# A change to a kernel

A Trainium2 kernel in raw Bass. Each change is traced through the code before it is run; then its result is given, and at the end why.

## The inputs

From the reference program:

~~~python
D_MODEL = 1024
BATCH = 1
SEQ = 256
DEPTH = 2
CTX_LEN = 256
GRID_W = 64
N_EVEN = (DEPTH + 1) // 2
N_ODD = DEPTH // 2
N_MOD = 6
NORM_EPS = 1e-6
D_LRU = D_MODEL // 2
LRU_HEADS = 8
LRU_HEAD_DIM = D_LRU // LRU_HEADS
LRU_CONV_W = 4
LRU_C = 8.0
D_CONV = D_MODEL // 2
CONF_WIDTH = 31
EVEN_IN = 2 * D_LRU + 2 * D_CONV
EVEN_OUT = D_LRU + D_CONV
HEAD_DIM = 128
N_Q_HEADS = D_MODEL // HEAD_DIM
N_KV_HEADS = 2
GQA_GROUP = N_Q_HEADS // N_KV_HEADS
ROT_AXIS_DIM = HEAD_DIM // 2
ROPE_THETA = 10000.0
Q_BLOCK = 128
ODD_IN = (N_Q_HEADS + 2 * N_KV_HEADS) * HEAD_DIM
N_EXPERTS = 16
N_GROUPS = 4
EXPERTS_PER_GROUP = N_EXPERTS // N_GROUPS
TOP_K = 2
D_EXPERT = D_MODEL // 2
kernel_name = 'hybrid_rglru_conformer_gqa_moe_dit'
~~~

The reference program's inputs, by name, type and shape:

~~~text
x: float32 [1, 256, 1024]
c: float32 [1, 1024]
ctx: float32 [1, 256, 1024]
c_ctx: float32 [1024]
ada_w: float32 [2, 1024, 6144]
ada_b: float32 [2, 6144]
norm_mix_g: float32 [2, 1024]
norm_ffn_g: float32 [2, 1024]
ev_w_in: float32 [1, 1024, 2048]
ev_w_out: float32 [1, 1024, 1024]
lru_conv_w: float32 [1, 4, 512]
lru_conv_b: float32 [1, 512]
lru_w_r: float32 [1, 2, 8, 64, 64]
lru_b_r: float32 [1, 2, 8, 64]
lru_w_i: float32 [1, 2, 8, 64, 64]
lru_b_i: float32 [1, 2, 8, 64]
lru_lambda: float32 [1, 2, 512]
cf_dw_w: float32 [1, 31, 512]
cf_dw_b: float32 [1, 512]
cf_ln_g: float32 [1, 512]
cf_ln_b: float32 [1, 512]
at_w_qkv: float32 [1, 1024, 1536]
at_w_out: float32 [1, 1024, 1024]
at_q_norm_g: float32 [1, 128]
at_k_norm_g: float32 [1, 128]
router_w: float32 [1024, 16]
router_bias: float32 [16]
exp_w_gate: float32 [2, 16, 1024, 512]
exp_w_up: float32 [2, 16, 1024, 512]
exp_w_down: float32 [2, 16, 512, 1024]
final_norm_g: float32 [1024]
~~~

## The kernel

This version passes the check below. Parts that the changes do not touch are left out, as marked.

~~~python
from contextlib import ExitStack
import numpy as np
import concourse.bass as bass
from concourse import mybir
F32 = mybir.dt.float32
BF16 = mybir.dt.bfloat16
I32 = mybir.dt.int32
ALU = mybir.AluOpType
ACT = mybir.ActivationFunctionType
AX = mybir.AxisListType.X
P = 128
D = 1024
KD = D // P
CTX, SEQ = 256, 256
TOK = CTX + SEQ
NT = TOK // P
CT = CTX // P
NMOD = 6
# ... lines 19 to 22 left out
JT = DL // P
# ... lines 24 to 26 left out
HEADS, KVH, DH = 8, 2, 128
# ... lines 28 to 31 left out
GMAX = 34
MAXT = TOK // MT
C_C, C_CC, C_MIXG, C_CONVB, C_CONVW = 0, 8, 16, 32, 36
# ... lines 35 to 38 left out
SH1, SC1, G1, SH2, SC2, G2 = range(NMOD)
LAT, CON = 0, 1
# ... lines 41 to 44 left out
PRE_SLOT = [3, 4, 5, 2, 0, 1, 2, 3, 4, 5, 3, 4, 5, 3, 0, 1, 2, 4, 3, 1, 5, 2, 4, 3]
# ... lines 46 to 58 left out
ADA_ROUTING = 3
CONV_FIRST = {2: 2, 5: 2, 8: 2, 11: 2}
CONV_AT = {1: 9, 2: 8, 3: 13, 4: 11, 5: 3, 6: 6, 7: 12, 8: 3, 9: 6, 10: 12, 11: 3, 12: 8, 13: 10, 14: 10}
MID_SLOT = [3, 4, 5, 0, 1, 2, 3, 4, 5, 3, 4]
SETS = 3
TRIOS = E // SETS
assert E == SETS * TRIOS + 1
def build(nc, a):
    assert len(PRE) == len(PRE_SLOT) and RING == 6
    pre_n, mid_n = ([slots.count(i) for i in range(3 * SETS)] for slots in (PRE_SLOT, MID_SLOT))
# ... lines 69 to 71 left out
    with ExitStack() as ctx:
        def sb(name, shape, dt=F32):
            return ctx.enter_context(nc.sbuf_tensor(name, shape, dt))
# ... lines 75 to 81 stand in the diff
        ring = sb("weight_ring", [P, RING, 4096])
        x = sb("x", [P, NT, D])
        hT = sb("hT", [P, KD, TOK])
        arena = sb("arena", [P, 15648])
        ident = sb("ident", [P, P])
# ... lines 87 to 96 left out
        epsc = sb("epsc", [P, 1])
# ... lines 98 to 101 left out
        mods = sb("mods", [P, 2, NMOD * KD, 2])
        a1 = sb("a1", [P, 2, KD, 2])
        wbd = sb("wbd", [P, 2, 2, JT, 64])
# ... lines 105 to 114 left out
        gates2 = sb("gates2", [P, 2, NT])
# ... lines 116 to 118 left out
        slot_tab = sb("slot_tab", [P, GMAX, 2])
        slot_cur = sb("slot_cur", [P, 2])
        ctl = sb("ctl", [P, 3, E], I32)
        att = sb("att", [P, 4, 16])
        qk_ss = sb("qk_ss", [P, 2, 24])
        def reg(off, n):
            return arena[:, off:off + n]
        xn = reg(0, 4096).rearrange("p (t d) -> p t d", t=NT)
# ... lines 127 to 131 left out
        xpad = reg(6400, JT * 2 * XP).rearrange("p (j s n) -> p j s n", j=JT, s=2)
        cat = reg(8480, 4096).rearrange("p (k n) -> p k n", k=KD)
        lru = reg(12576, 3072).rearrange("p (b w n) -> p b w n", b=2, w=3)
# ... lines 135 to 141 stand in the diff
        hrow = reg(0, 4096).rearrange("p (t d) -> p t d", t=NT)
        q = reg(4096, 2048).rearrange("p (t n) -> p t n", t=2)
        kv = reg(6144, 2048).rearrange("p (t n) -> p t n", t=NT)
# ... lines 145 to 154 left out
        xg_in = reg(1536, 512)
        actT = reg(2048, 256).rearrange("p (c n) -> p c n", c=2)
        y_sb = reg(2304, 512)
# ... lines 158 to 163 stand in the diff
        used = [sem(f"chunk_used{i}") for i in range(RING)]
# ... lines 165 to 167 left out
        s_part, s_col, s_red = sem("ada_partials"), sem("ada_transposed"), sem("ada_summed")
        s_mods = sem("mods_ready")
        s_ss = [sem(f"squares{i}") for i in range(5)]
        s_xn = [sem(f"xn_ready{i}") for i in range(2)]
        s_xT = [sem(f"xn_transposed{i}") for i in range(2)]
        s_hTd = [sem(f"hT_even{i}") for i in range(2)]
        s_hTa = [sem(f"hT_odd{i}") for i in range(2)]
# ... lines 175 to 177 left out
        s_kd = sem("decay_exp")
# ... lines 179 to 185 stand in the diff
        s_res = [sem(f"residual_added{l}") for l in range(2)]
        s_h = [sem(f"h_rows_ready{l}") for l in range(2)]
# ... lines 188 to 197 left out
        s_oh = sem("one_hots")
        s_id = sem("ids")
        s_rt = [sem(f"routed{l}") for l in range(2)]
        s_gt = [sem(f"gate_weights{l}") for l in range(2)]
# ... lines 202 to 213 left out
        s_y = [sem(f"tile_out{l}") for l in range(2)]
        s_yo = sem("tile_out_stored")
# ... lines 216 to 223 stand in the diff
        s_s, s_m, s_p, s_on = sem("score_product"), sem("score_max"), sem("prob_exp"), sem("head_out_scaled")
# ... lines 225 to 251 left out
        def toks(l):
# ... lines 253 to 259 stand in the diff
        def mask_b(l):
            n = len(toks(l))
            return rt(l, 0, 32).bitcast(BF16)[:, 0:16 * n].rearrange("p (t e) -> p t e", t=n)
        def oh_slot(l):
            n = len(toks(l))
            if l:
                return rt(l, 64, 512)[:, 0:2 * n * P].rearrange("p (i s) -> p i s", s=P)
            return rt(l, 64, 512).bitcast(BF16)[:, 0:2 * n * P].rearrange("p (i s) -> p i s", s=P)
        def oh_tile(l):
            n = len(toks(l))
            if l:
                return rt(l, 576, 408)[:, 0:2 * n * 3 * GMAX].rearrange("p (i w g) -> p i w g", w=3, g=GMAX)
            return rt(l, 576, 272).bitcast(BF16)[:, 0:2 * n * 2 * GMAX].rearrange("p (i w g) -> p i w g", w=2, g=GMAX)
        def score_sb(l):
# ... lines 274 to 279 stand in the diff
        @block.sync
        def _(sp):
            for i, (kind, l, c) in enumerate(PRE):
                slot = PRE_SLOT[i]
                if PRE_COUNT[i] > 1:
                    sp.wait_ge(used[slot], PRE_COUNT[i] - 1)
                sp.dma_start(wide(slot), chunk_src(kind, l, c)).then_inc(landed[slot], 16)
            def load(l, e, b, m):
                slot = 3 * b + m
                w = [a["exp_w_gate"][l], a["exp_w_up"][l], a["exp_w_down"][l]][m].rearrange("e (k p) n -> e p k n", p=P)
                sp.dma_start(deep(slot) if m == 2 else wide(slot), w[e]).then_inc(landed[slot], 16)
# ... lines 291 to 303 left out
            def experts(l):
# ... lines 305 to 315 left out
                else:
# ... lines 317 to 319 left out
                    sp.wait_ge(s_qkv, NT + 4)
                    load(l, 2, 2, 2)
                    sp.wait_ge(s_pt, 2 * HEADS)
                    sp.wait_ge(s_o, 2 * HEADS)
# ... lines 324 to 327 left out
                        load(l, 1, 1, m)
# ... lines 329 to 334 stand in the diff
                        end = sp.value_load(ctl[0:1, 2, bass.ds(trio * SETS + (b - SETS), 1)], min_val=1, max_val=32)
                        load_expert(l, trio * SETS + b, b, lambda m: expert_done(l, end, m), trio)
                end = sp.value_load(ctl[0:1, 2, E - 1 - SETS:E - SETS], min_val=1, max_val=32)
# ... lines 338 to 340 left out
            count = list(pre_n)
            for (kind, l, c), slot in zip(MID, MID_SLOT):
                if count[slot] == pre_n[slot]:
# ... lines 344 to 350 stand in the diff
            experts(1)
            for i in range(SEQ // P):
                sp.wait_ge(s_fin, i + 1)
                sp.dma_start(a["out"][0, P * i:P * i + P, :], fin[:, i, :]).then_inc(s_out, 16)
            sp.wait_ge(s_out, 16 * SEQ // P)
        @block.tensor
        def _(pe):
            mm = nc.tensor.matmul
            tr = nc.tensor.transpose
# ... lines 360 to 365 left out
            state = {"chunk": 0, "ada": 0}
# ... lines 367 to 391 left out
            def ada_columns(bank=7):
                n = state["ada"] - 1
                pe.wait_ge(s_part, n + 1)
                if n:
                    pe.wait_ge(s_red, n)
# ... lines 397 to 422 stand in the diff
                if j == 0:
                    slots[part] = early_chunk("in", 0, IN_CHUNK[part])
                slot = slots[part]
                if m >= 4:
                    before, jb = STEPS[m - 4]
# ... lines 428 to 434 stand in the diff
                if m - 1 in ADA_AFTER:
                    ada_columns()
# ... lines 437 to 441 left out
                if m in UNIT_AT:
# ... lines 443 to 449 left out
                    for g in range(2):
                        for hf in (0, 64):
# ... lines 452 to 465 stand in the diff
                    slot = early_chunk("out0", 0, c) if first else next_chunk()
# ... lines 467 to 515 left out
            def router(l):
                n = len(toks(l))
                def logits(i0, i1, count):
# ... lines 519 to 524 left out
                    pe.wait_ge(s_rpe[l], count)
                    pe.wait_ge(s_red, state["ada"])
# ... lines 527 to 530 left out
                rows_transpose(l, n - 1)
# ... lines 532 to 537 stand in the diff
                   skip_group_check=True)
# ... lines 539 to 548 left out
                pe.wait_ge(s_oh, l + 1)
                for i in range(2 * n):
                    last = mm(ps[:, 4, 0:(2 + l) * GMAX], oh_slot(l)[:, i, :], oh_tile(l)[:, i, :, :].rearrange("p w g -> p (w g)"),
                              start=(i == 0), stop=(i == 2 * n - 1))
# ... lines 553 to 560 stand in the diff
                        pe.wait_ge(s_xg0, 16 * l + 16)
                    else:
                        pe.wait_ge(s_xg[l], count + (-1))
# ... lines 564 to 573 left out
            def moe(l):
# ... lines 575 to 578 left out
                if l:
                    pe.wait_ge(s_gt[1], 1)
                    for bank in range(4, 8):
                        half = 512 * (bank % 2)
# ... lines 583 to 585 left out
                def tiles_of(trio, b, first, end):
# ... lines 587 to 589 left out
                    with pe.Fori(first, end) as g:
# ... lines 591 to 598 left out
                        def act_transpose(c):
                            pe.wait_ge(s_ac[l], g * 2 + (c + 1))
                            dst = ps[:, 1, 256 + P * c:256 + P * c + P] if l else ps[:, 3 + 3 * c, 0:P]
# ... lines 602 to 638 left out
                if l:
                    pe.wait_ge(s_y[l], end + 1)
                    pe.wait_ge(s_spr, end + 1)
                    combine_tile()
# ... lines 643 to 666 stand in the diff
                c, i = un // 2, un % 2
                bank = QT_BANK[un]
# ... lines 669 to 679 left out
            pe.wait_ge(s_red, state["ada"])
            for un in range(4):
# ... lines 682 to 684 left out
                for k in range(KD):
                    if un == 2 and k == 3:
                        transpose_heads(0)
# ... lines 688 to 694 stand in the diff
                last.then_inc(s_qkv, 1)
# ... lines 696 to 698 left out
                if un == 1:
                    pe.wait_ge(s_qkve, NT)
                    pe.wait_ge(s_qn, 1)
                    for kh in range(KVH):
# ... lines 703 to 709 stand in the diff
            pe.wait_ge(s_qn, 4)
# ... lines 711 to 750 left out
        def _(dve):
# ... lines 752 to 757 left out
            def link(ins):
                dve.wait_ge(s_dve, mark(ins))
# ... lines 760 to 769 left out
            dve.sem_inc(s_pc, 1)
            def normalise(l, dst=None):
                invert(rstd[:, l, :])
                for t in range(NT):
                    v.tensor_scalar(xn[:, t, :], x[:, t, :], rstd[:, l, t:t + 1], None, ALU.mult).then_inc(s_xn[l], 1)
            def modulate_columns(l):
                for k in range(0, KD, 2):
                    dve.wait_ge(s_xT[l], k + 1)
                    for vv, lo in ((CON, 0), (LAT, CTX)):
# ... lines 779 to 784 stand in the diff
            def sum_columns(count, bank=7):
                for _ in range(count):
                    n = ada[0]
# ... lines 788 to 790 left out
                    v.tensor_reduce(mods[:, l, 4 * c:4 * c + 4, :],
                                    ps[:, bank, :].rearrange("p (i g m) -> p i m g", i=4, g=4)[:, :, 0:2, :], AX,
                                    ALU.add).then_inc(s_red, 1)
            def add_bias(l, c0, c1):
                dve.wait_ge(s_red, ada[0])
# ... lines 796 to 913 left out
            def add_residual(l, tiles, bc_of, after):
                n_t = len(tiles)
                for c in range(2):
                    for i, t in enumerate(tiles):
# ... lines 918 to 922 left out
                        tmp = junk[:, 512 * (m % 2):512 * (m % 2) + 512]
# ... lines 924 to 927 left out
            def moe_norm(l, i, gain, shift):
# ... lines 929 to 933 left out
                v.tensor_tensor(hrow[:, t - CT * l, :], hrow[:, t - CT * l, :], (mb, mb1)[l][shift], ALU.add).then_inc(s_h[l], 1)
            dve.wait_ge(s_fill, 32)
            def after_residual(c, i):
                if c == 0 and i == 0 or 4 * c + i - 1 in ADA_DURING:
                    sum_columns(1)
                if c:
# ... lines 940 to 945 stand in the diff
                w = E * n
# ... lines 947 to 953 stand in the diff
                    b4, e4 = (z.rearrange("p (m i j) -> p m i j", i=4, j=4) for z in (before, equal))
                    vj = src.unsqueeze(2).to_broadcast([P, m, 4, 4])
                    vi = src.unsqueeze(3).to_broadcast([P, m, 4, 4])
# ... lines 957 to 1007 left out
                def choice_gates():
# ... lines 1009 to 1013 left out
                    for c in range(2):
                        link(v.tensor_tensor(e4[:, c, :, :], val3, hl3[:, c, :].unsqueeze(2).to_broadcast([P, n, E]), ALU.is_equal))
# ... lines 1016 to 1022 stand in the diff
                link(v.tensor_tensor(d3, starts, hl.unsqueeze(2).to_broadcast([P, m, GMAX]), ALU.is_le))
# ... lines 1024 to 1036 left out
                link(v.tensor_tensor(oh_slot(l), s_.unsqueeze(2).to_broadcast([P, m, P]),
                                     iota_s[:, :].unsqueeze(1).to_broadcast([P, m, P]), ALU.is_equal))
                dve.sem_inc(s_oh, 1)
# ... lines 1040 to 1046 stand in the diff
                dve.sem_inc(s_rt[l], 1)
                if l:
                    link(v.tensor_scalar(slot_tab[:, :, 0], ids, 0.5, pcol[:, 3:4], ALU.mult, ALU.subtract))
# ... lines 1050 to 1069 stand in the diff
                    dve.wait_ge(s_gu[l], g * 2 + 3)
                    for c in range(2):
                        v.tensor_tensor(act_in[:, P * c:P * c + P], act_sl[:, P * c:P * c + P], ps[:, 2, P * c:P * c + P],
                                        ALU.mult).then_inc(s_ac[l], 1)
                    if l:
# ... lines 1075 to 1081 left out
                        v.tensor_tensor(y_sb, ps[:, 3, :], mb[1][:, 0:512], ALU.mult).then_inc(s_y[l], 1)
                    else:
                        dve.wait_ge(s_at[l], g * 2 + 1)
# ... lines 1085 to 1106 stand in the diff
            route(0)
# ... lines 1108 to 1118 stand in the diff
                if t >= 1:
# ... lines 1120 to 1122 left out
            dve.sem_inc(s_mods, 1)
# ... lines 1124 to 1173 left out
            scale = float(DH) ** -0.5
# ... lines 1175 to 1212 left out
        def _(act):
# ... lines 1214 to 1235 left out
            def squares(row, which, tiles, after=None):
                for i, t in enumerate(tiles):
# ... lines 1238 to 1241 left out
                    at = i if which == 4 else t
# ... lines 1243 to 1250 left out
            ada = [0]
            def ada_read(bank=6):
                n = ada[0]
                slot, count = ADA_AT[n]
                act.wait_ge(used[slot], count)
                if n >= 2:
                    act.wait_ge(s_col, n - 1)
                s.activation(ada_part[:, n % 2, :], ps[:, bank, :], ACT.Copy).then_inc(s_part, 1)
                ada[0] += 1
            for n in range(4):
                ada_read()
            def modulate_columns(l):
                for k in range(1, KD, 2):
                    act.wait_ge(s_xT[l], k + 1)
                    for vv, lo in ((CON, 0), (LAT, CTX)):
# ... lines 1266 to 1271 stand in the diff
            s.activation(lam_t[:, 0, :], lam_t[:, 0, :], ACT.Exp, scale=-1.0).then_inc(s_act, 1)
# ... lines 1273 to 1300 left out
            for m, (part, j) in enumerate(STEPS):
                act.wait_ge(s_in, m + 1)
                bank = ps[:, m % 4, :]
# ... lines 1304 to 1307 left out
                elif part == XA:
# ... lines 1309 to 1311 left out
                    s.activation(u[:, j, :], bank, ACT.Identity, scale=par[:, wc:wc + 1],
                                 bias=par[:, C_CONVB + j:C_CONVB + j + 1]).then_inc(s_xa, 1)
                elif part == GA:
                    act.wait_ge(s_sq1, 2 * j + 2)
                    s.activation(u[:, j, :], bank, ACT.Gelu_apprx_tanh).then_inc(s_ga, 1)
# ... lines 1317 to 1320 left out
                if m in UNIT_AT:
# ... lines 1322 to 1328 stand in the diff
                s.activation(hT[:, j, :], cat[:, JT + j, :], ACT.Square).then_inc(s_sqc, 1)
            ada_read()
            act.wait_ge(s_var, 1)
            rms(ln_r, ps[:, 5, :], 1.0)
            for j in range(JT):
# ... lines 1334 to 1343 stand in the diff
                if l and i:
                    act.wait_ge(s_rp[l], i)
                at = 0 if l else P * i
                s.activation(h_cols[l][:, :, at:at + P].rearrange("p (b k) n -> p b k n", b=2),
                             ps[:, 4:6, :].rearrange("p b (k n) -> p b k n", k=4), ACT.Copy).then_inc(s_h2[l], 1)
# ... lines 1349 to 1364 left out
            def router(l):
                n = len(toks(l))
                for count, (i0, i1) in enumerate(((0, n - 1), (n - 1, n))):
                    if count:
                        rows_columns(l, n - 1)
                        s.activation(att[:, 3, 0:1], epsc[:, 0:1], ACT.Sigmoid)
                    act.wait_ge(s_rp[l], count + 1)
                    s.activation(ada_part[:, 0, P * i0:P * i1], ps[:, 6, P * i0:P * i1], ACT.Copy).then_inc(s_rpe[l], 1)
# ... lines 1373 to 1380 stand in the diff
                def tile_columns(count):
                    act.wait_ge(s_xt[l], count + 1)
                    s.activation(xgT.rearrange("p k n -> p (k n)"), ps[:, 0, :], ACT.Copy).then_inc(s_xgT[l], 1)
                if not l:
                    act.sem_inc(s_yo, 16)
                tile_columns(1)
                with act.Fori(0, total) as g:
# ... lines 1388 to 1390 left out
                    if not l:
                        act.wait_ge(s_y[0], g + 2)
                        rows = y_dram.rearrange("(g s) (h n) -> g h s n", s=MT, h=2)
                        for hf in range(2):
# ... lines 1395 to 1423 stand in the diff
            s.activation(sq_big[:, 0:1024].rearrange("p (t n) -> p t n", t=NT), kv[:, :, 0:KVH * DH], ACT.Square).then_inc(s_sq, 1)
            act.wait_ge(s_qss, 1)
            rms(qk_ss[:, 0, 0:8], qk_ss[:, 0, 0:8], DH)
            def query_columns(un):
                c, i = un // 2, un % 2
                act.wait_ge(s_qkT, 2 + un + 1)
                s.activation(qT[:, 4 * c:4 * c + 4, P * i:P * i + P], ps[:, QT_BANK[un], :].rearrange("p (h n) -> p h n", h=4),
                             ACT.Copy).then_inc(s_qkTe, 1)
# ... lines 1432 to 1439 left out
            scale = float(DH) ** -0.5
            def prob_exp(n):
# ... lines 1442 to 1444 left out
                s.activation(prob[:, n % 2, :], ps[:, SCORE_BANK[n % 3], :], ACT.Exp, scale=scale, bias=att[:, 0, n:n + 1],
                             accum_out=att[:, 1, n:n + 1]).then_inc(s_p, 1)
            def prob_columns(n):
# ... lines 1448 to 1450 left out
                s.activation(pT[:, n % 2, :, :], ps[:, 2 + n % 2, :].rearrange("p (k n) -> p k n", k=NT),
                             ACT.Copy).then_inc(s_pte, 1)
# ... lines 1453 to 1455 left out
            query_rms(1)
# ... lines 1457 to 1463 stand in the diff
            query_rms(2)
# ... lines 1465 to 1486 left out
        def _(pool):
            g = nc.gpsimd
            step = [0]
            def link(ins):
                step[0] += 1
                ins.then_inc(s_pool, 1)
                pool.wait_ge(s_pool, step[0])
# ... lines 1494 to 1530 left out
            g.dma_start(rbias[:, :], a["router_bias"].unsqueeze(0).to_broadcast([P, E])).then_inc(s_aux, 16)
            g.dma_start(qg[:, :], a["at_q_norm_g"].to_broadcast([P, DH])).then_inc(s_aux, 16)
            g.dma_start(kg[:, :], a["at_k_norm_g"].to_broadcast([P, DH])).then_inc(s_aux, 16)
# ... lines 1534 to 1538 left out
                            x[:, :, :]).then_inc(s_fill, 16)
# ... lines 1540 to 1546 stand in the diff
            row_in(mb[1], mod_dram[0][LAT, 0], s_g1)
# ... lines 1548 to 1552 left out
            def moe(l):
                tiles = toks(l)
                n = len(tiles)
                for i, t in enumerate(tiles):
                    pool.wait_ge(s_h[l], i + 1)
                    g.dma_start(h_dram[l][P * i:P * i + P, :], hrow[:, t - CT * l, :]).then_inc(s_hst[l], 16)
# ... lines 1559 to 1564 stand in the diff
                for k, dst, ready in ((0, xg, s_xg0), (1, xg_in, s_xgs[l])):
                    g.indirect_dma_start(dst, None, halves, bass.IndirectOffsetOnAxis(gidx[:, k:k + 1], 0)).then_inc(ready, 16)
                total = pool.value_load(ctl[0:1, 2, E - 1:E], min_val=E, max_val=32)
                if l:
                    pool.wait_ge(s_gt[1], 1)
                    g.dma_start(fing, a["final_norm_g"].unsqueeze(0).to_broadcast([P, D])).then_inc(s_aux, 16)
# ... lines 1571 to 1574 left out
                with pool.Fori(0, total + 0) as k:
# ... lines 1576 to 1585 left out
                    pool.sem_inc(s_pool, 1)
                    start()
                pool.wait_ge(s_xgs[l], total * 16 + 16)
                pool.sem_inc(s_pool, 1)
            def expert_rows():
                total = pool.value_load(ctl[0:1, 2, E - 1:E], min_val=E, max_val=32)
                pool.wait_ge(s_yo, total * 32 + 16)
                pool.sem_inc(s_pool, 1)
                for i in range(NT):
# ... lines 1595 to 1609 stand in the diff
            row_in(mb1[3], mod_dram[1][1], s_nr)
# ... lines 1611 to 1613 left out
QT_BANK = (2, 3, 3, 3)
ADA_AT = ([(PRE_SLOT[i], PRE_COUNT[i]) for i, (kind, _, _) in enumerate(PRE) if kind == "ada"] +
# ... lines 1616 to 1621 left out
def rope_table():
    grid_w, half = 64, 64
# ... lines 1624 to 1643 left out
~~~

## The check

Each version is built for the chip and then run in the instruction-level simulator with its race detector on. The run must end, and the outputs must be finite and agree with the reference within bounds. A version can fail by a data race, a semaphore race, a deadlock, NaN or inf, wrong values, a read of memory that it has not written, or a refusal by the build. The simulator fills memory that was never written with NaN and refuses most reads of bytes that still belong to an earlier tile.

## Change 1, to the kernel above

~~~diff
--- before.py
+++ after.py
@@ -75,7 +75,7 @@
         def sem(name):
             return ctx.enter_context(nc.semaphore(name))
         h_dram = [nc.dram_tensor(f"h_rows{l}", [(TOK, SEQ)[l], D], F32, kind="Internal").ap() for l in range(2)]
-        mod_dram = [nc.dram_tensor("mod_rows0", [2, 3, D], F32, kind="Internal").ap(),
+        mod_dram = [nc.dram_tensor("mod_rows0", [2, 4, D], F32, kind="Internal").ap(),
                     nc.dram_tensor("mod_rows1", [4, D], F32, kind="Internal").ap()]
         y_dram = nc.dram_tensor("y_rows", [32 * MT, D], F32, kind="Internal").ap()
         ps = ctx.enter_context(nc.psum_tensor("ps", [P, 8, 512], F32))
@@ -135,7 +135,8 @@
         prow = reg(8480, 3 * P).rearrange("p (i n) -> p i n", i=3)
         mb = [reg(12576, D), reg(13600, D), reg(4096, D), reg(5120, D), reg(6144, D), reg(7168, D)]
         junk = reg(14624, 1024)
-        mod_rows = [reg(1536, 2 * P)[0:24, :], junk[0:32, 0:P]]
+        mod_rows = [reg(1536, 2 * P)[0:24, :], junk[0:8, 0:2 * P], junk[0:32, 0:P]]
+        g2_diff, g2_lat, g2_mat = reg(12576, 512), reg(13088, 512), reg(13600, 512)
         mb1 = [mb[0], mb[1], x[:, 0, :], x[:, 1, :]]
         h_cols = [hT, mb[1].rearrange("p (k n) -> p k n", k=KD)]
         sq_row = [reg(3072, 1024), ada_part.rearrange("p b n -> p (b n)")]
@@ -158,6 +159,7 @@
         yg = reg(4096, 8192).rearrange("p (c t d) -> p c t d", c=2, t=NT)
         fin = reg(4096, 2048).rearrange("p (t d) -> p t d", t=2)
         fing = reg(12576, D)
+        oh_wide = wbd.rearrange("p g d j o -> p (g d j o)").rearrange("p (i s) -> p i s", i=2 * NT)
         after_lru = wbd.rearrange("p g d j o -> p (g d j o)")
         iota_tok, spread = after_lru[:, 0:SEQ], after_lru[:, SEQ:2 * SEQ]
         landed = [sem(f"chunk_landed{i}") for i in range(3 * SETS)]
@@ -179,7 +181,7 @@
         s_cvd = sem("conv_vector")
         s_mean, s_xc, s_sqc, s_var, s_nrm, s_cat = (sem("ln_mean"), sem("ln_centred"), sem("ln_squares"), sem("ln_var"),
                                                     sem("ln_scaled"), sem("mix_ready"))
-        s_bcm, s_bc = sem("broadcast_product"), sem("broadcast_ready")
+        s_wide, s_cg, s_g2m = sem("slots_widened"), sem("slot_columns_read"), sem("gate_matrix")
         s_modT, s_mrow = sem("mods_transposed"), sem("mod_rows_read")
         s_mst, s_g1, s_nr, s_g2 = sem("mod_rows_stored"), sem("mixer_gate_in"), sem("norm_rows_in"), sem("moe_gate_in")
         s_op = [sem(f"out_product{l}") for l in range(2)]
@@ -216,8 +218,6 @@
         s_yg = [sem(f"expert_rows_in{t}") for t in range(NT)]
         s_cur, s_spr, s_cb = sem("slot_column"), sem("spread_matrix"), sem("tile_combined")
         s_x2 = sem("moe_added")
-        s_xp = sem("moe_added_pool")
-        s_yw, s_yt = sem("first_choice_weighted"), sem("choices_summed")
         s_qkv, s_qkve, s_sq, s_qn = sem("qkv_product"), sem("qkv_read"), sem("qk_squares"), sem("qk_roped")
         s_qss = sem("qk_sums")
         s_qkT, s_qkTe = sem("qk_transposed"), sem("qk_columns")
@@ -253,7 +253,6 @@
             return list(range(NT)) if l == 0 else list(range(CT, NT))
         def cond_of(t):
             return CON if t < CT else LAT
-        BC = [(CON, 0), (LAT, 1)]
         RT = (8192, 2048)
         def rt(l, off, n):
             return reg(RT[l] + off, n)
@@ -274,6 +273,8 @@
             return rt(l, (848, 984)[l], 64)[:, 0:E * len(toks(l))]
         def logit_sb(l):
             return rt(l, (912, 1048)[l], 64)[:, 0:E * len(toks(l))]
+        OH_GATE = 3600
+        oh_gate = rt(0, OH_GATE, 2 * NT * GMAX).rearrange("p (i g) -> p i g", g=GMAX)
         def summed(i):
             return ps[:, 4 + 2 * i:6 + 2 * i, :].rearrange("p b n -> p (b n)")
         block = ctx.enter_context(nc.Block())
@@ -329,6 +330,7 @@
                 sp.wait_ge(s_gt[l], 1)
                 if l == 0:
                     sp.wait_ge(s_xg0, 16)
+                    sp.wait_ge(s_id, 2)
                     load(l, 2, 2, 1)
                 with sp.Fori(1, TRIOS) as trio:
                     for b in range(SETS):
@@ -344,7 +346,7 @@
                     expert_done(0, ends[slot // 3], slot % 3)
                 else:
                     sp.wait_ge(used[slot], count[slot])
-                if sum(count) - sum(pre_n) == 3:
+                if sum(count) - sum(pre_n) == 4:
                     sp.wait_ge(s_yg[NT - 1], 32)
                 count[slot] += 1
                 sp.dma_start(wide(slot), chunk_src(kind, l, c)).then_inc(landed[slot], 16)
@@ -397,26 +399,41 @@
                 for i in range(4):
                     last = tr(ps[:, bank, P * i:P * i + P], ada_part[:, n % 2, P * i:P * i + P], ident[:, :])
                 last.then_inc(s_col, 1)
-            def xn_transposes(l, k0=0, k1=KD):
-                pe.wait_ge(s_xn[l], NT)
+            def xn_transposes(k0, k1):
+                pe.wait_ge(s_xn[0], NT)
                 for k in range(k0, k1):
                     if k == 5:
                         pe.wait_ge(s_part, state["ada"])
                     if k == 6:
                         pe.wait_ge(s_red, state["ada"])
-                        if l:
-                            pe.wait_ge(s_bc, 2)
                     for t in range(NT):
                         last = tr(ps[:, k, P * t:P * t + P], xn[:, t, P * k:P * k + P], ident[:, :])
-                    last.then_inc(s_xT[l], 1)
-            def columns_ready(l, k):
-                pe.wait_ge(s_hTa[l] if k % 2 else s_hTd[l], k // 2 + 1)
+                    last.then_inc(s_xT[0], 1)
+            def half_transposes(half):
+                pe.wait_ge(s_xn[1], CT * (half + 1))
+                for pair in range(KD // 2):
+                    if half:
+                        pe.wait_ge(s_hTa[1] if pair % 2 else s_hTd[1], 2 * (pair // 2) + 2)
+                    elif pair == 1:
+                        pe.wait_ge(s_part, state["ada"])
+                    elif pair == 3:
+                        pe.wait_ge(s_red, state["ada"])
+                    for k in (2 * pair, 2 * pair + 1):
+                        for t in range(CT):
+                            at = 256 * (k % 2) + P * t
+                            last = tr(ps[:, 4 + pair, at:at + P], xn[:, CT * half + t, P * k:P * k + P], ident[:, :])
+                    last.then_inc(s_xT[1], 1)
+            def columns_ready(k):
+                pe.wait_ge(s_hTa[0] if k % 2 else s_hTd[0], k // 2 + 1)
+            def half_ready(k, half):
+                pair = k // 2
+                pe.wait_ge(s_hTa[1] if pair % 2 else s_hTd[1], 4 * half + 2 * (pair // 2) + k % 2 + 1)
             for n in range(4):
                 if n == 3:
-                    xn_transposes(0, 0, 6)
+                    xn_transposes(0, 6)
                 ada_product()
                 ada_columns()
-            xn_transposes(0, 6, KD)
+            xn_transposes(6, KD)
             evac = {GATE: s_sg, VAL: s_v, XA: s_xa, GA: s_ga}
             slots = {}
             for m, (part, j) in enumerate(STEPS):
@@ -428,7 +445,7 @@
                     pe.wait_ge(evac[before], (jb + 1) * (1 + (before == XA)))
                 for k in range(KD):
                     if m == 0:
-                        columns_ready(0, k)
+                        columns_ready(k)
                     last = mm(ps[:, m % 4, :], wide(slot)[:, k, P * j:P * j + P], hT[:, k, :],
                               start=(k == 0), stop=(k == KD - 1))
                 last.then_inc(s_in, 1)
@@ -452,14 +469,6 @@
                             last = mm(ps[hf:hf + 64, 4 + g, :], wbd[hf:hf + 64, g, d, jj, :], u[hf:hf + 64, jj, :],
                                       start=True, stop=True)
                     last.then_inc(s_gm, 1)
-            def broadcast(n):
-                v = BC[n][0]
-                if n:
-                    pe.wait_ge(s_bc, n)
-                for k in range(KD):
-                    last = tr(ps[:, 6 + k // 4, P * (k % 4):P * (k % 4) + P],
-                              mods[:, 0, 8 * G2 + k, v:v + 1].to_broadcast([P, P]), ident[:, :])
-                last.then_inc(s_bcm, 1)
             def project(l, tiles, lhs, first=False, between=lambda c, i: None):
                 n_t = len(tiles)
                 for c in range(2):
@@ -532,6 +541,10 @@
                 logits(n - 1, n, 2)
                 if l == 0:
                     ada_product(0)
+                    pe.wait_ge(s_mods, 3)
+                    for v in (LAT, CON):
+                        last = tr(ps[0:8, 2, P * v:P * v + P], mods[:, 0, 8 * G2:8 * G2 + 8, v], ident[:, :])
+                    last.then_inc(s_modT, 1)
                 pe.wait_ge(s_mask, l + 1)
                 mk = mask_b(l)
                 mm(ps[:, 4, 0:E * n], trib[:, :], mk.rearrange("p t e -> p (t e)"), start=True, stop=(n == 1),
@@ -553,8 +566,14 @@
                 last.then_inc(s_id, 1)
                 if l == 0:
                     ada_columns(3)
+                    pe.wait_ge(s_mrow, 2)
                     ada_product(2)
                     ada_columns(3)
+                    pe.wait_ge(s_wide, 1)
+                    pe.wait_ge(s_gt[0], 1)
+                    for i in range(2 * n):
+                        last = mm(ps[:, 5, 0:GMAX], oh_wide[:, i, :], oh_gate[:, i, :], start=(i == 0), stop=(i == 2 * n - 1))
+                    last.then_inc(s_id, 1)
             def tile_transposes(l, count, k0, k1):
                 if k0 == 0:
                     if isinstance(count, int):
@@ -643,24 +662,27 @@
                 for i in range(3 * SETS):
                     seen[i] += moe_n[i]
             router(0)
-            broadcast(0)
-            broadcast(1)
             moe(0)
             for _ in range(3):
                 ada_product(5)
                 ada_columns(7)
-            xn_transposes(1)
+            half_transposes(0)
             slot = next_chunk()
             for t in range(NT):
                 for k in range(KD):
-                    if t == 0:
-                        columns_ready(1, k)
+                    if t % CT == 0:
+                        half_ready(k, t // CT)
                     last = mm(ps[:, t, :], hT[:, k, P * t:P * t + P], wide(slot)[:, k, :], start=(k == 0), stop=(k == KD - 1))
                 last.then_inc(s_qkv, 1)
-                if t >= 1:
+                if t == 0:
+                    half_transposes(1)
+                if t >= 2:
                     ada_columns(7)
-                if t < 3:
+                if t:
+                    if t == 1:
+                        half_ready(KD - 1, 1)
                     ada_product(5)
+            ada_columns(7)
             pe.wait_ge(s_qkv, NT)
             pe.sem_inc(used[slot], 1)
             def transpose_heads(un):
@@ -688,7 +710,7 @@
                     if un == 3 and k == 3:
                         pe.wait_ge(s_qkTe, 4)
                         scores(0)
-                        pe.wait_ge(s_mrow, 2)
+                        pe.wait_ge(s_mrow, 3)
                         scores(1)
                     last = mm(ps[:, 4 + un, :], hT[:, k, P * (CT + i):P * (CT + i) + P], wide(slot)[:, k, :],
                               start=(k == 0), stop=(k == KD - 1), skip_group_check=True)
@@ -703,7 +725,7 @@
                         for t in range(NT):
                             last = tr(ps[:, 2 + kh, P * t:P * t + P], kv[:, t, DH * kh:DH * kh + DH], ident[:, :])
                         last.then_inc(s_qkT, 1)
-                    pe.wait_ge(s_mods, 4)
+                    pe.wait_ge(s_mods, 5)
                     tr(ps[0:32, 1, 0:P], mods[:, 1, 8 * G1:8 * (G2 + 1), LAT], ident[:, :]).then_inc(s_modT, 1)
                 if un == 2:
                     transpose_heads(1)
@@ -779,6 +801,13 @@
                         last = v.tensor_scalar(hT[:, k, lo:lo + 256], ps[:, k, lo:lo + 256], a1[:, l, k, vv:vv + 1],
                                                mods[:, l, 8 * SH1 + k, vv:vv + 1], ALU.mult, ALU.add)
                     last.then_inc(s_hTd[l], 1)
+            def modulate_half(half):
+                vv = (CON, LAT)[half]
+                for k in (0, 1, 4, 5):
+                    at = 256 * (k % 2)
+                    dve.wait_ge(s_xT[1], 4 * half + k // 2 + 1)
+                    v.tensor_scalar(hT[:, k, CTX * half:CTX * half + 256], ps[:, 4 + k // 2, at:at + 256], a1[:, 1, k, vv:vv + 1],
+                                    mods[:, 1, 8 * SH1 + k, vv:vv + 1], ALU.mult, ALU.add).then_inc(s_hTd[1], 1)
             dve.wait_ge(s_x, 32)
             normalise(0)
             ada = [0]
@@ -940,6 +969,7 @@
                     moe_norm(0, i, *((2, 3) if i < CT else (4, 5)))
             add_residual(0, range(NT), lambda t: 0 if cond_of(t) == CON else 1, after_residual)
             link(add_bias(0, 10, 12))
+            dve.sem_inc(s_mods, 1)
             def route(l):
                 tiles = toks(l)
                 n = len(tiles)
@@ -947,7 +977,7 @@
                 at = [(976, 1112)[l]]
                 def tmp(size):
                     at[0] += size
-                    assert RT[l] + at[0] <= (12288, 4096)[l]
+                    assert at[0] <= (OH_GATE, 2048)[l]
                     return rt(l, at[0] - size, size)
                 def ranks(src, m):
                     before, equal, out = tmp(m * 16), tmp(m * 16), tmp(m * 4)
@@ -1016,7 +1046,7 @@
                         link(v.tensor_tensor(e4[:, c, :, :], e4[:, c, :, :], w3, ALU.mult))
                         link(v.tensor_reduce(gates2[:, c, 0:n], e4[:, c, :, :], AX, ALU.add))
                 m = 2 * n
-                d_ = rt(l, 64, m * GMAX) if l else tmp(m * GMAX)
+                d_ = rt(l, 64, m * GMAX) if l else rt(0, OH_GATE, m * GMAX)
                 in_, s_, t64 = tmp(m * GMAX), tmp(m), tmp(m)
                 d3, i3 = (z.rearrange("p (i g) -> p i g", i=m) for z in (d_, in_))
                 starts = iota_g[:, :].unsqueeze(1).to_broadcast([P, m, GMAX])
@@ -1040,7 +1070,7 @@
                 if not l:
                     v.tensor_copy(row_i[:, :, 0:n], hl3)
                     sum_columns(1, 3)
-                dve.wait_ge(s_id, l + 1)
+                dve.wait_ge(s_id, 1 + 2 * l)
                 ids = tmp(GMAX)
                 link(v.tensor_scalar(ids, ps[:, 4, GMAX:2 * GMAX], 2.0 * P, pcol[:, 2:3], ALU.mult, ALU.add))
                 link(v.tensor_tensor(gidx[:, :], ps[:, 4, 0:GMAX], ids, ALU.add))
@@ -1050,20 +1080,29 @@
                     link(v.scalar_tensor_tensor(slot_tab[:, :, 0], ps[:, 4, 0:GMAX], 0.5, slot_tab[:, :, 0], ALU.mult, ALU.add))
                     link(v.tensor_copy(slot_tab[:, :, 1], ps[:, 4, 2 * GMAX:3 * GMAX]))
                 else:
+                    v.tensor_scalar(slot_tab[:, :, 0], ps[:, 4, GMAX:2 * GMAX], CT - 0.5, None, ALU.is_lt)
                     sum_columns(1, 3)
                     choice_gates()
+                    for c in range(2):
+                        last = v.tensor_tensor(oh_gate[:, n * c:n * c + n, :], i3[:, n * c:n * c + n, :],
+                                               gates2[:, c, 0:n].unsqueeze(2).to_broadcast([P, n, GMAX]), ALU.mult)
+                        link(last)
                 dve.sem_inc(s_gt[l], 1)
                 if l == 0:
                     sum_columns(1, 3)
                     link(add_bias(1, 0, 6))
                     dve.sem_inc(s_mods, 1)
                     link(gain(a1[:, 1, :, :], 1, SC1, C_MIXG + 8))
+                    dve.wait_ge(s_id, 2)
+                    link(v.tensor_copy(slot_tab[:, :, 1], ps[:, 5, 0:GMAX]))
+                    dve.wait_ge(s_g2, 64)
+                    link(v.tensor_tensor(g2_diff, g2_diff, g2_lat, ALU.subtract))
             def moe(l):
                 total = dve.value_load(ctl[0:1, 2, E - 1:E], min_val=E, max_val=32)
                 dve.sem_inc(s_y[l], 1)
                 if l:
                     dve.sem_inc(s_spr, 1)
-                    dve.wait_ge(s_g2, 16)
+                    dve.wait_ge(s_g2, 80)
                     link(v.tensor_copy(mb[1][64:128, 0:512], mb[1][64:128, 512:1024]))
                 with dve.Fori(0, total) as g:
                     dve.wait_ge(s_sl[l], g + 1)
@@ -1085,22 +1124,18 @@
                         v.tensor_copy(actT[:, 0, :], ps[:, 3, 0:P]).then_inc(s_aT[l], 1)
                         dve.wait_ge(s_at[l], g * 2 + 2)
                         v.tensor_copy(actT[:, 1, :], ps[:, 6, 0:P]).then_inc(s_aT[l], 1)
+                        v.tensor_copy(slot_cur[:, :], slot_tab[:, g, :]).then_inc(s_cg, 1)
+                        dve.wait_ge(s_cg, g + 1)
+                        v.scalar_tensor_tensor(g2_mat, g2_diff, slot_cur[:, 0:1], g2_lat, ALU.mult, ALU.add).then_inc(s_g2m, 1)
+                        dve.wait_ge(s_g2m, g + 1)
                         dve.wait_ge(s_dn[l], g + 1)
                         dve.wait_ge(s_yo, g * 32 + 16)
-                        v.tensor_copy(y_sb, ps[:, 4, :]).then_inc(s_y[l], 1)
+                        v.scalar_tensor_tensor(y_sb, ps[:, 4, :], slot_cur[:, 1:2], g2_mat, ALU.mult, ALU.mult).then_inc(s_y[l], 1)
                 return total
-            def combine(i, g, n_bc):
-                t = i
-                y0, y1 = yg[:, 0, i, :], yg[:, 1, i, :]
+            def combine(i):
                 dve.wait_ge(s_yg[i], 32)
-                dve.wait_ge(s_yw, i + 1)
-                link(v.scalar_tensor_tensor(y0, y1, gates2[:, 1, i:i + 1], y0, ALU.mult, ALU.add))
-                dve.wait_ge(s_bc, n_bc)
-                link(v.tensor_tensor(y0, y0, mb[g], ALU.mult))
-                if i % 2 == 0:
-                    dve.sem_inc(s_yt, 1)
-                else:
-                    v.tensor_tensor(x[:, t, :], x[:, t, :], y0, ALU.add).then_inc(s_x2, 1)
+                link(v.tensor_tensor(x[:, i, :], x[:, i, :], yg[:, 0, i, :], ALU.add))
+                v.tensor_tensor(x[:, i, :], x[:, i, :], yg[:, 1, i, :], ALU.add).then_inc(s_x2, 1)
             def normalise_tile(t):
                 invert(rstd[:, 1, t:t + 1])
                 v.tensor_scalar(xn[:, t, :], x[:, t, :], rstd[:, 1, t:t + 1], None, ALU.mult).then_inc(s_xn[1], 1)
@@ -1108,11 +1143,12 @@
             moe(0)
             sum_columns(3)
             for i in range(NT):
-                combine(i, *((0, 1) if i < CT else (1, 2)))
+                combine(i)
                 if i:
                     normalise_tile(i - 1)
+            modulate_half(0)
             normalise_tile(NT - 1)
-            modulate_columns(1)
+            modulate_half(1)
             for t in range(NT):
                 dve.wait_ge(s_qkv, t + 1)
                 v.tensor_copy(kv[:, t, :], ps[:, t, :]).then_inc(s_qkve, 1)
@@ -1266,6 +1302,13 @@
                         last = s.activation(hT[:, k, lo:lo + 256], ps[:, k, lo:lo + 256], ACT.Identity,
                                             scale=a1[:, l, k, vv:vv + 1], bias=mods[:, l, 8 * SH1 + k, vv:vv + 1])
                     last.then_inc(s_hTa[l], 1)
+            def modulate_half(half):
+                vv = (CON, LAT)[half]
+                for k in (2, 3, 6, 7):
+                    at = 256 * (k % 2)
+                    act.wait_ge(s_xT[1], 4 * half + k // 2 + 1)
+                    s.activation(hT[:, k, CTX * half:CTX * half + 256], ps[:, 4 + k // 2, at:at + 256], ACT.Identity,
+                                 scale=a1[:, 1, k, vv:vv + 1], bias=mods[:, 1, 8 * SH1 + k, vv:vv + 1]).then_inc(s_hTa[1], 1)
             act.wait_ge(s_mods, 1)
             modulate_columns(0)
             act.wait_ge(s_kd, 1)
@@ -1322,7 +1365,7 @@
                     coefficients(UNIT_AT[m])
             def mod_rows_read(l, bank):
                 act.wait_ge(s_modT, l + 1)
-                s.activation(mod_rows[l], ps[0:(24, 32)[l], bank, 0:P * (2 - l)], ACT.Copy).then_inc(s_mrow, 1)
+                s.activation(mod_rows[l], ps[0:(24, 8, 32)[l], bank, 0:(2 * P, 2 * P, P)[l]], ACT.Copy).then_inc(s_mrow, 1)
             mod_rows_read(0, 5)
             for j in range(JT):
                 act.wait_ge(s_xc, j + 1)
@@ -1334,10 +1377,6 @@
                 act.wait_ge(s_nrm, j + 1)
                 s.activation(cat[:, JT + j, :], cat[:, JT + j, :], ACT.Silu,
                              bias=par[:, C_LNB + j:C_LNB + j + 1]).then_inc(s_cat, 1)
-            def read_broadcast(n):
-                act.wait_ge(s_h[0], NT)
-                act.wait_ge(s_bcm, n + 1)
-                s.activation(mb[BC[n][1]].rearrange("p (b n) -> p b n", b=2), ps[:, 6:8, :], ACT.Copy).then_inc(s_bc, 1)
             def rows_columns(l, i):
                 t = toks(l)[i]
                 act.wait_ge(s_h2m[l], i + 1)
@@ -1373,8 +1412,12 @@
                 act.wait_ge(s_ls, l + 1)
                 s.activation(score_sb(l), logit_sb(l), ACT.Sigmoid).then_inc(s_sc, 1)
                 if l == 0:
-                    for i in range(ADA_ROUTING):
-                        ada_read(i)
+                    ada_read(0)
+                    mod_rows_read(1, 2)
+                    ada_read(1)
+                    act.wait_ge(s_oh, 1)
+                    s.activation(oh_wide, oh_slot(0), ACT.Copy).then_inc(s_wide, 1)
+                    ada_read(2)
             def moe(l):
                 act.wait_ge(s_rt[l], 1)
                 total = act.value_load(ctl[0:1, 2, E - 1:E], min_val=E, max_val=32)
@@ -1395,29 +1438,22 @@
                             act.dma_start(rows[g, hf], y_sb[64 * hf:64 * hf + 64, :]).then_inc(s_yo, 16)
                 return total
             router(0)
-            read_broadcast(0)
-            read_broadcast(1)
             moe(0)
-            def weight(i):
-                act.wait_ge(s_yg[i], 32)
-                s.activation(yg[:, 0, i, :], yg[:, 0, i, :], ACT.Copy, scale=gates2[:, 0, i:i + 1]).then_inc(s_yw, 1)
             def next_rms(l, i):
                 if not l:
-                    act.wait_ge(s_x2 if i % 2 else s_xp, i // 2 + 1)
+                    act.wait_ge(s_x2, i + 1)
                 if i:
                     act.wait_ge(s_ss[2 + 2 * l], i)
                 s.activation(junk, summed(i) if l else x[:, i, :], ACT.Square, accum_out=ss[:, 1, i:i + 1]).then_inc(s_ss[2 + 2 * l], 1)
                 rms(rstd[:, 1, i:i + 1], ss[:, 1, i:i + 1], D, 2 + 2 * l, i + 1)
             for _ in range(3):
                 ada_read(5)
-            for i in range(NT):
-                weight(i)
-                if i == 0:
-                    s.activation(att[:, 3, 1:2], epsc[:, 0:1], ACT.Sqrt)
-                if i:
-                    next_rms(0, i - 1)
+            s.activation(att[:, 3, 1:2], epsc[:, 0:1], ACT.Sqrt)
+            for i in range(NT - 1):
+                next_rms(0, i)
+            modulate_half(0)
             next_rms(0, NT - 1)
-            modulate_columns(1)
+            modulate_half(1)
             for _ in range(3):
                 ada_read(5)
             act.wait_ge(s_qkve, NT)
@@ -1457,7 +1493,7 @@
             for kh in range(KVH):
                 act.wait_ge(s_qkT, kh + 1)
                 s.activation(kT[:, kh, :], ps[:, 2 + kh, :], ACT.Copy).then_inc(s_qkTe, 1)
-            mod_rows_read(1, 1)
+            mod_rows_read(2, 1)
             query_columns(0)
             query_squares(2)
             query_columns(1)
@@ -1540,7 +1576,7 @@
             def row_in(dst, src, done):
                 g.dma_start(dst, src.unsqueeze(0).to_broadcast([P, D])).then_inc(done, 16)
             pool.wait_ge(s_mrow, 1)
-            g.dma_start(mod_dram[0].rearrange("v i (k n) -> (i k) v n", n=P), mod_rows[0].rearrange("p (v n) -> p v n", v=2)).then_inc(s_mst, 16)
+            g.dma_start(mod_dram[0][:, 0:3].rearrange("v i (k n) -> (i k) v n", n=P), mod_rows[0].rearrange("p (v n) -> p v n", v=2)).then_inc(s_mst, 16)
             pool.wait_ge(s_mst, 16)
             pool.wait_ge(s_scan, JT)
             row_in(mb[0], mod_dram[0][CON, 0], s_g1)
@@ -1559,6 +1595,15 @@
                 if l:
                     pool.wait_ge(s_rp[l], n)
                     row_in(mb1[1], mod_dram[1][3], s_g2)
+                else:
+                    pool.wait_ge(s_mrow, 2)
+                    g.dma_start(mod_dram[0][:, 3].rearrange("v (k n) -> k v n", n=P),
+                                mod_rows[1].rearrange("p (v n) -> p v n", v=2)).then_inc(s_mst, 16)
+                    pool.wait_ge(s_mst, 32)
+                    for dst, c in ((g2_diff, CON), (g2_lat, LAT)):
+                        for hf in range(2):
+                            g.dma_start(dst[64 * hf:64 * hf + 64, :],
+                                        mod_dram[0][c, 3, 512 * hf:512 * hf + 512].unsqueeze(0).to_broadcast([64, 512])).then_inc(s_g2, 16)
                 pool.wait_ge(s_rt[l], 1)
                 pool.wait_ge(s_hst[l], 16 * n)
                 halves = h_dram[l].rearrange("t (h n) -> (t h) n", h=2)
@@ -1595,15 +1640,12 @@
                     for c in range(2):
                         g.indirect_dma_start(yg[:, c, i, :], None, y_dram,
                                              bass.IndirectOffsetOnAxis(row_i[:, c, i:i + 1], 0)).then_inc(s_yg[i], 16)
-                for i in range(0, NT, 2):
-                    pool.wait_ge(s_yt, i // 2 + 1)
-                    g.tensor_tensor(x[:, i, :], x[:, i, :], yg[:, 0, i, :], ALU.add).then_inc(s_xp, 1)
             moe(0)
             expert_rows()
             link(g.iota(iota_tok, [[1, SEQ]], base=0, channel_multiplier=0, **kw))
-            pool.wait_ge(s_mrow, 2)
-            g.dma_start(mod_dram[1].rearrange("i (k n) -> (i k) n", n=P), mod_rows[1]).then_inc(s_mst, 16)
-            pool.wait_ge(s_mst, 32)
+            pool.wait_ge(s_mrow, 3)
+            g.dma_start(mod_dram[1].rearrange("i (k n) -> (i k) n", n=P), mod_rows[2]).then_inc(s_mst, 16)
+            pool.wait_ge(s_mst, 48)
             pool.wait_ge(s_qn, 5)
             row_in(mb1[0], mod_dram[1][0], s_g1)
             row_in(mb1[2], mod_dram[1][2], s_nr)
~~~

### Trace

1. Hunks in order.
- `mod_dram[0]` grows to [2,4,D]; `mod_rows` gains `junk[0:8, 0:256]`; `g2_diff`, `g2_lat`, `g2_mat` overlay `mb[0]` and half of `mb[1]`; `oh_wide` aliases `wbd`.
- Semaphores: `s_wide`, `s_cg`, `s_g2m` added; `s_bcm`, `s_bc`, `s_xp`, `s_yw`, `s_yt` removed.
- `oh_gate` at arena 8192+3600, 8×34 words.
- SP: new wait `s_id>=2`; the `s_yg` wait moves from MID load 3 to 4.
- PE: `half_transposes` into banks 4–7, `half_ready`; `broadcast` removed; G2 transposes into `ps[0:8, 2]`; gate matmul into `ps[:, 5, 0:34]`; qkv loop reordered; `s_mrow` 3, `s_mods` 5.
- DVE: `modulate_half`, extra `s_mods` increment, `d_` moved onto `oh_gate`, `slot_tab` for layer 0, `g2_mat` in the loop, `combine` reduced to two adds.
- ACT: `modulate_half`, `mod_rows_read` with three cases, copy into `oh_wide`, `weight` removed.
- Pool: G2 rows stored and broadcast; counts of `s_mrow`, `s_mst` raised.

2. Counts. `s_id`: PE gives 1 (ids, layer 0), 2 (gate matmul), 3 (ids, layer 1); DVE waits `1 + 2 * l` = 1, 3, and 2 between them. `s_modT`/`s_mrow`: reads 0, 1, 2 wait 1, 2, 3; PE and pool wait 2 for the new rows and 3 for the last. `s_mst`: 16, 32, 48, each store waited before the next is issued. `s_g2`: four DMAs give 64, waited as a whole; the layer-1 row gives 80. `s_mods`: the new increment follows `link(add_bias(0, 10, 12))`, which covers G2 columns 40..47; the later wait rises 4 to 5. The counts agree.

3. Space. `oh_gate` spans 11792..12064, under `mb[0]` at 12576; the assert keeps temporaries below offset 3600. `wbd` holds 2·2·JT·64 = 1024 words at JT=4, and `oh_wide` is [P,8,128], matching `oh_slot(0)`. `mod_dram[0][:, 0:3]` merges `(i k)` with strides 1024 and 128×8, which fits.

4. Bank 2 in `router(0)`. Do the G2 transposes collide with `ada_product(2)`? PE writes `ps[0:8, 2, 0:256]`, ACT reads it after `s_modT>=2`, and `pe.wait_ge(s_mrow, 2)` stands before `ada_product(2)`. Closed by that wait.

5. `oh_gate` and bank 5. `d3` is consumed by linked ops before the new multiplies overwrite it; both carry `link(last)` before `sem_inc(s_gt)`, which PE waits. Bank 5's earlier ACT reader (`rows_columns`) precedes the `s_wide` copy on ACT, and PE waits `s_wide>=1`. DVE reads bank 5 after `s_id>=2`. The loop body on PE is left out.

6. New `slot_tab[:, :, 0]` write. `v.tensor_scalar(slot_tab..., ps[:, 4, ...], is_lt)` carries no link; its first reader, the copy into `slot_cur`, comes after many linked DVE ops. When may PE next write bank 4? It waits `s_gt[0]>=1` in the router, raised after those links, so the PSUM read has ended by then.

7. `g2_diff`, `g2_lat`. Pool overwrites `mb[0]` after `pool.wait_ge(s_h[l], i + 1)` for all four tiles; `moe_norm(0, ·)` comes after the residual reads of `mb[0]` on DVE. The removed `read_broadcast` used the same guard, `s_h[0]>=NT`, and here the guard is explicit in pool's loop. `junk[0:8]` as `mod_rows[1]`: ACT writes it after `s_sc` work, far behind the residual's `tmp`; the next ACT write, `next_rms`, depends on `s_x2`, which follows the `s_g2>=64` wait and hence `s_mst>=32`.

8. Loop body, DVE, layer 0. Trip g=0: `tensor_copy(slot_cur, slot_tab[:, 0, :])` incs `s_cg` to 1, waited; `g2_mat` written, `s_g2m` 1, waited; `y_sb` written reading `slot_cur[:, 1:2]` and `g2_mat`, incs `s_y[0]` to 2. Trip g=1 rewrites `slot_cur` and `g2_mat`. Is the read of trip 0 finished? DVE does not wait on `s_y`. It does wait `s_sl`, `s_gu`, `s_at` first; whether PE's tile 1 work waits `s_y` lies in left-out lines. The wait `s_yo>=48` comes only after the rewrite. The order is on one engine and write-after-read; the Trainium skill's VectorE page measures only read-after-write as unsafe. The first `g2_mat` reads `g2_diff` after the linked subtract. Values: half hf of the row sits on partitions 64hf.., and `g2_diff*is_ctx + g2_lat` selects CON or LAT. Operands are legal: one PSUM input at most, all starting at partition 0.

9. `combine`. `link(x += yg0)` then `x += yg1` with `s_x2`; ACT waits `s_x2>=i+1`; `normalise_tile(i-1)` reads `x[i-1]` after `invert`, which depends on ACT's rms and so on `s_x2`.

10. `half_transposes(0)`, pairs 0..3 write banks 4,5,6,7. Pair 1 waits `s_part` (ACT's bank-5 read), pair 3 waits `s_red` (DVE's bank-7 read). DVE reads banks 4 and 6 (k 0,1,4,5), ACT banks 5 and 7 (k 2,3,6,7), each after `s_xT[1]>=pair+1`. No bank is shared by two readers. Half 1: pair 0 waits `s_hTd>=2`, pair 1 `s_hTa>=2`, pair 2 `s_hTd>=4`, pair 3 `s_hTa>=4`: exactly the readers of that bank. `half_ready(k,1)`: k=0 waits 5, k=5 waits 8, k=7 waits `s_hTa>=8`. Correct.

11. Deadlock? DVE order: combine 0..3, normalise 0..2, `modulate_half(0)` (needs `s_xn>=2`, given), normalise 3 (needs ACT `next_rms(0,3)`, after ACT's half 0, which needs only `s_xT>=4`), `modulate_half(1)`. PE half 1 needs `s_xn>=4`. No cycle.

12. Ada work in the qkv loop. t=1: `half_ready(7,1)` then product into bank 5, so ACT's bank-5 reads are done. t=2: columns into bank 7, product; t=3: columns, product; final columns. PE's `ada_columns` shift one trip later than before: DVE at t=1 waits for columns issued after t=2's matmuls, which need `s_hTd>=8`, already given before the DVE loop. PE's columns at t=3 wait `s_red`, from DVE's t=1 sum; the final ones wait the t=2 sum. No cycle. Bank 7 is next written by the q product un=3, after `pe.wait_ge(s_red, state["ada"])`.

13. SP. The `s_yg` wait now covers load index 4 (slot 1) onward rather than 3 (slot 0). It delays bandwidth only: the ring slot is guarded by `expert_done` or `used`. The new `s_id>=2` guards `load(0,2,2,1)`; what set 2 overlays is defined in left-out lines.

14. `oh_wide` over `wbd`. The LRU matmuls precede the router by many waits. Later `iota_tok` overwrites it on pool after `expert_rows`, which follows the experts and so the gate matmul.

15. Weighing. Counts, banks and values agree on the printed lines. The riskiest access is the rewrite of `slot_cur`/`g2_mat` in trip g+1 against the `y_sb` read in trip g, on one engine, separated by several waited ops; next is bank 5 in half 1, closed by `half_ready(KD - 1, 1)`. The forecast is a pass, with a data race the likeliest alternative.

Verdict before the run: it passes the check (chance of passing: 66 in 100).

### Result

The version passed the check. It also gave the right result on a Trainium2 chip.

## Why change 1 passed

A near version failed with a data race:

~~~text
PsumBankConflict: PSUM bank conflict (core 0): DVE READ(ps) and the earlier PE WRITE(ps) both use PSUM bank 4, partitions 0-31, and nothing orders them: the earlier instruction is PE instruction #1665 and engine DVE is only synchronized with PE instructions through #1663.
Prior Instruction I-1705 :  PE Matmult out=[dt.float32@ps_set+2432:[[4096, 128], [1, 128]]] in=[dt.float32@ident_set:[[128, 128], [1, 128]], dt.float32@arena_set+1152:[[15648, 128], [1, 128]]] start_tensor_calc=True stop_tensor_calc=True is_transpose=True tile_size=(128, 128) tile_position=(0, 0)  update:S[xn_transposed1]++1
[cut]
~~~

From that version to this one (the hunks that bear on the fault; 3 others are left out):

~~~diff
--- before.py
+++ after.py
@@ -412,15 +412,21 @@
             def half_transposes(half):
                 pe.wait_ge(s_xn[1], CT * (half + 1))
-                for k in range(KD):
-                    if k == 2 and not half:
+                for pair in range(KD // 2):
+                    if half:
+                        pe.wait_ge(s_hTa[1] if pair % 2 else s_hTd[1], 2 * (pair // 2) + 2)
+                    elif pair == 1:
                         pe.wait_ge(s_part, state["ada"])
-                    if k == 6 and not half:
+                    elif pair == 3:
                         pe.wait_ge(s_red, state["ada"])
-                    for t in range(CT):
-                        at = 256 * (k % 2) + P * t
-                        last = tr(ps[:, 4 + k // 2, at:at + P], xn[:, CT * half + t, P * k:P * k + P], ident[:, :])
+                    for k in (2 * pair, 2 * pair + 1):
+                        for t in range(CT):
+                            at = 256 * (k % 2) + P * t
+                            last = tr(ps[:, 4 + pair, at:at + P], xn[:, CT * half + t, P * k:P * k + P], ident[:, :])
                     last.then_inc(s_xT[1], 1)
-            def columns_ready(l, k, half=0):
-                pe.wait_ge(s_hTa[l] if k % 2 else s_hTd[l], k // 2 + 1 + 4 * half)
+            def columns_ready(k):
+                pe.wait_ge(s_hTa[0] if k % 2 else s_hTd[0], k // 2 + 1)
+            def half_ready(k, half):
+                pair = k // 2
+                pe.wait_ge(s_hTa[1] if pair % 2 else s_hTd[1], 4 * half + 2 * (pair // 2) + k % 2 + 1)
             for n in range(4):
                 if n == 3:
@@ -799,7 +804,8 @@
             def modulate_half(half):
                 vv = (CON, LAT)[half]
-                for k in range(0, KD, 2):
-                    dve.wait_ge(s_xT[1], KD * half + k + 1)
-                    v.tensor_scalar(hT[:, k, CTX * half:CTX * half + 256], ps[:, 4 + k // 2, 0:256], a1[:, 1, k, vv:vv + 1],
+                for k in (0, 1, 4, 5):
+                    at = 256 * (k % 2)
+                    dve.wait_ge(s_xT[1], 4 * half + k // 2 + 1)
+                    v.tensor_scalar(hT[:, k, CTX * half:CTX * half + 256], ps[:, 4 + k // 2, at:at + 256], a1[:, 1, k, vv:vv + 1],
                                     mods[:, 1, 8 * SH1 + k, vv:vv + 1], ALU.mult, ALU.add).then_inc(s_hTd[1], 1)
             dve.wait_ge(s_x, 32)
@@ -1299,7 +1305,8 @@
             def modulate_half(half):
                 vv = (CON, LAT)[half]
-                for k in range(1, KD, 2):
-                    act.wait_ge(s_xT[1], KD * half + k + 1)
-                    s.activation(hT[:, k, CTX * half:CTX * half + 256], ps[:, 4 + k // 2, 256:512], ACT.Identity,
+                for k in (2, 3, 6, 7):
+                    at = 256 * (k % 2)
+                    act.wait_ge(s_xT[1], 4 * half + k // 2 + 1)
+                    s.activation(hT[:, k, CTX * half:CTX * half + 256], ps[:, 4 + k // 2, at:at + 256], ACT.Identity,
                                  scale=a1[:, 1, k, vv:vv + 1], bias=mods[:, 1, 8 * SH1 + k, vv:vv + 1]).then_inc(s_hTa[1], 1)
             act.wait_ge(s_mods, 1)
~~~

The riskiest new code is `half_transposes`, which packs two columns `k` into each of banks 4 to 7. The Trainium skill's page "PSUM — Partial Sum Buffer" gives the rule: two engines in one bank and quadrant at once collide even at different addresses, so the guard goes by bank.

The near version guarded by column. It incremented `s_xT[1]` after each `k`, and DVE read `ps[:, 4 + k // 2, 0:256]` after `s_xT[1] >= KD * half + k + 1`. In half 0, for k=0, that wait is 1, met while PE still writes k=1 into columns 256:512 of bank 4. The message fits: a DVE read of bank 4, synchronized only through #1663, against PE write #1665. That write is a transpose at `ps_set+2432` (4·512+384) from `arena_set+1152` (tile 1, column 128), so k=1, t=1.

The passing version moves `last.then_inc(s_xT[1], 1)` after the whole `pair`, so each count means a full bank is written. Each bank has one reader: DVE takes `(0, 1, 4, 5)`, banks 4 and 6; ACT takes `(2, 3, 6, 7)`, banks 5 and 7. Before half 1 rewrites a bank, `pe.wait_ge(s_hTa[1] if pair % 2 else s_hTd[1], 2 * (pair // 2) + 2)` waits for both reads of it.

The trace in hindsight. Step 10 decided it: one `s_xT[1]` count per bank, one reader per bank, and waits 2, 2, 4, 4 before half 1. Step 7 (`moe_norm` after the residual reads, the waits between the residual's `tmp` and the `s_sc` work), step 12 (DVE's `sum_columns` in the qkv loop) and step 13 (what set 2 overlays) rested on left-out lines. Step 8 left the `slot_cur`/`g2_mat` rewrite against the previous trip's read without a closing line. The race detector accepted it and the chip run gave the right result. Printed waits bear on it. `g2_mat` is rewritten after `dve.wait_ge(s_cg, g + 1)`, a wait on a DVE instruction later than that read. `slot_cur` is rewritten after the `s_at` waits, and PE's `act_transpose` waits on `s_ac`, which DVE raises after the previous trip's `y_sb` instruction. The increment of `s_at` is not printed.

To carry over. When a change packs several PE outputs into one PSUM bank, check that the semaphore a reader waits on fires after the last write into that bank, that only one engine reads the bank at a time, and that the next PE write waits for every read of it.
